# A change to a kernel

A Trainium2 kernel in Tile. Each change is traced through the code before it is run; then its result is given, and at the end why.

## The inputs

From the reference program:

~~~python
D_MODEL = 1024
BATCH = 1
SEQ = 128
DEPTH = 2
DEC_BATCH = 1
DEC_SEQ = 512
PAST_LEN = 128
GRID_W = 64
N_MIXERS = 2
N_ATTN_LAYERS = (DEPTH + 1) // 2
N_REC_LAYERS = DEPTH // 2
N_HEADS = 16
N_KV_HEADS = 4
HEAD_DIM = D_MODEL // N_HEADS
AXIS_DIM = HEAD_DIM // 2
ATTN_WIDTH = N_HEADS * HEAD_DIM
KV_WIDTH = N_KV_HEADS * HEAD_DIM
Q_BLOCK = 128
ROPE_THETA = 10000.0
REC_EXPAND = 128
N_REC_HEADS = D_MODEL // REC_EXPAND
REC_DK = REC_EXPAND
REC_DV = D_MODEL // N_REC_HEADS
REC_KEY_WIDTH = N_REC_HEADS * REC_DK
REC_VAL_WIDTH = N_REC_HEADS * REC_DV
CHUNK = 16
NORM_EPS = 1e-6
LN_EPS = 1e-5
DEEPNORM_ALPHA = (2.0 * DEPTH) ** 0.25
DEEPNORM_BETA = (8.0 * DEPTH) ** -0.25
kernel_name = "hybrid_gqa_hgrn2_diffusion_step"
_drawn_inputs = setup_inputs
def setup_inputs(seed: int = 0) -> dict:
    key = jax.random.key(seed)
    ks = jax.random.split(key, 20)
    f32 = jnp.float32
    attn_in_w = 2 * ATTN_WIDTH + 2 * KV_WIDTH
    rec_in_w = 3 * REC_KEY_WIDTH + 2 * REC_VAL_WIDTH
    return {
        'x_prompt': jax.random.normal(ks[0], (BATCH, SEQ, D_MODEL), f32),
        'x_sample': jax.random.normal(ks[1], (DEC_BATCH, DEC_SEQ, D_MODEL), f32),
        'cache_k': jax.random.normal(ks[2], (DEC_BATCH, N_ATTN_LAYERS, PAST_LEN, N_KV_HEADS, HEAD_DIM), f32),
        'cache_v': jax.random.normal(ks[3], (DEC_BATCH, N_ATTN_LAYERS, PAST_LEN, N_KV_HEADS, HEAD_DIM), f32),
        'state_rec': 0.5 * jax.random.normal(ks[4], (DEC_BATCH, N_REC_LAYERS, 2, N_REC_HEADS, REC_DK, REC_DV), f32),
        'c': jax.random.normal(ks[5], (DEC_BATCH, D_MODEL), f32),
        'c_ctx': jax.random.normal(ks[6], (D_MODEL,), f32),
        'ada_w': 0.3 * D_MODEL ** -0.5 * jax.random.normal(ks[7], (DEPTH, D_MODEL, 3 * D_MODEL), f32),
        'ada_b': 0.02 * jax.random.normal(ks[8], (DEPTH, 3 * D_MODEL), f32),
        'attn_w_in': D_MODEL ** -0.5 * jax.random.normal(ks[9], (N_ATTN_LAYERS, D_MODEL, attn_in_w), f32),
        'attn_q_gain': 1.0 + 0.05 * jax.random.normal(ks[10], (N_ATTN_LAYERS, HEAD_DIM), f32),
        'attn_k_gain': 1.0 + 0.05 * jax.random.normal(ks[11], (N_ATTN_LAYERS, HEAD_DIM), f32),
        'attn_w_out': DEEPNORM_BETA * ATTN_WIDTH ** -0.5 * jax.random.normal(ks[12], (N_ATTN_LAYERS, ATTN_WIDTH, D_MODEL), f32),
        'rec_w_in': D_MODEL ** -0.5 * jax.random.normal(ks[13], (N_REC_LAYERS, D_MODEL, rec_in_w), f32),
        'rec_lower_bounds': 0.1 * jax.random.normal(ks[14], (DEPTH, 2, REC_KEY_WIDTH), f32),
        'rec_norm_gain': 1.0 + 0.05 * jax.random.normal(ks[15], (N_REC_LAYERS, REC_DV), f32),
        'rec_w_out': DEEPNORM_BETA * REC_VAL_WIDTH ** -0.5 * jax.random.normal(ks[16], (N_REC_LAYERS, REC_VAL_WIDTH, D_MODEL), f32),
        'ln_gain': 1.0 + 0.05 * jax.random.normal(ks[17], (DEPTH, D_MODEL), f32),
        'ln_bias': 0.02 * jax.random.normal(ks[18], (DEPTH, D_MODEL), f32),
    }
def setup_inputs(seed=0):
    import zlib
    import numpy as np
    out = dict(_drawn_inputs(seed))
    spreads = {}
    factors = {'cache_k': 8.0,
     'cache_v': 8.0,
     'state_rec': 8.0,
     'attn_q_gain': 8.0,
     'attn_w_out': 5.79,
     'rec_norm_gain': 28.04}
    for name, (base, spread) in spreads.items():
        noise = np.random.default_rng([zlib.crc32(name.encode()), seed]).standard_normal(out[name].shape)
        drawn = base * np.exp(spread * noise) if base else spread * noise
        out[name] = jnp.asarray(drawn.astype(out[name].dtype))
    for name, factor in factors.items():
        out[name] = (out[name] * factor).astype(out[name].dtype)
    return out
~~~

## The kernel

This version passes the check below. Parts that the changes do not touch are left out, as marked.

~~~python
import math
from collections import deque
from contextlib import ExitStack, nullcontext
import numpy as np
import concourse.bass as bass
import concourse.tile as tile
from concourse import mybir
from concourse._compat import with_exitstack
F32 = mybir.dt.float32
F32R = mybir.dt.float32r
U8 = mybir.dt.uint8
AF = mybir.ActivationFunctionType
ALU = mybir.AluOpType
AX = mybir.AxisListType
P = 128
# ... lines 16 to 51 left out
class Side:
    def __init__(self, *items):
        self.items = list(items)
    def step(self):
        while self.items:
            ready = self.items[0][2:]
            if ready and not ready[0]():
                return False
            try:
                next(self.items[0][1])
                return True
            except StopIteration:
                self.items.pop(0)
        return False
    def until(self, name):
        while any(i[0] == name for i in self.items):
            assert self.step()
    def finish(self):
        while self.step():
            pass
def weave(main, side, ratio):
    acc = 0.0
    for _ in main:
        acc += ratio() if callable(ratio) else ratio
        while acc >= 1.0:
            acc -= 1.0
            side.step()
class Lane:
    def __init__(self):
        self.t, self.due, self.gens = 0.0, 0.0, deque()
    def add(self, gen):
        self.gens.append([gen, self.t])
    def step(self):
        gen, start = self.gens[0]
        gap = next(gen, None)
        if gap is None:
            self.gens.popleft()
            self.due = self.t
        elif start is None:
            self.due = max(self.due, self.t - SLIP) + gap
        else:
            self.due = max(self.t, start + gap)
            self.gens[0][1] = None
    def advance(self, dt):
        self.t += dt
        while self.gens and self.t >= self.due:
            self.step()
    def finish(self, left=0):
        while len(self.gens) > left:
            self.step()
def drain(gen):
    for _ in gen:
        pass
@with_exitstack
def hybrid_step(ctx: ExitStack, tc: tile.TileContext, a: dict, o: dict):
    nc = tc.nc
    PSUM = bass.MemoryType.PSUM
    def pool(name, bufs, **kw):
        return tc.tile_pool(name=name, bufs=bufs, **kw)
    const = ctx.enter_context(pool("const", 1))
    tiny = ctx.enter_context(pool("tiny", 4))
# ... lines 113 to 134 stand in the diff
    nc.scalar.dma_start(small, a["small"])
    sel = small[:, 16:18]
    adab = view(small, 18, [[3 * KT, 2], [KT, 3], [1, KT]])
    sil = const.tile([P, KT, 32], F32, name="sil")
    nc.vector.memset(sil, 0.0)
    warm = const.tile([P, 1], F32, name="warm")
    nc.scalar.activation(warm, sil[:, 0, 31:32], AF.Silu)
    nc.scalar.activation(sil[:, :, 0:2], view(small, 0, [[2, KT], [1, 2]]), AF.Silu)
    ident = const.tile([P, P], F32, name="ident")
    nc.vector.tensor_scalar(adab[:, :, 1, :], adab[:, :, 1, :], 1.0, None, ALU.add)
    identr = const.tile([P, P], F32R, name="identr")
    eps = const.tile([P, 1], F32, name="eps")
    nc.vector.memset(eps, NORM_EPS)
    mhalf = const.tile([P, NKV * TT], F32, name="mhalf")
    nc.vector.memset(mhalf, -0.5)
    gcol = [const.tile([P, 2 * KT], F32, name=f"gcol{i}") for i in range(2)]
    gated = [dram.tile([1, 2 * D], F32, name=f"gated{i}") for i in range(2)]
    shsc = [const.tile([P, 2, KT, 2], F32, name=f"shsc{i}") for i in range(2)]
    def rsqrt(out, in_, scale, eps):
        n = in_.shape[-1]
        t = tiny.tile([P, NKV * TT], F32, tag="rs", name="rs_t")
        nc.vector.tensor_scalar(t[:, :n], in_, scale, eps, ALU.mult, ALU.add)
        nc.gpsimd.tensor_tensor(out, t[:, :n], mhalf[:, :n], ALU.pow)
    ahead = deque()
    order = deque()
    def load(dst, src):
        ins = nc.sync.dma_start(dst, src)
        if len(order) >= len(rest) - 8:
            tc.keep_in_program_order(ins)
    def load_parts(dst, src, n):
        w = dst.shape[-1] // n
        for i in range(n):
            load(dst[:, i * w:(i + 1) * w], src[:, i * w:(i + 1) * w])
    def pump():
        while order:
# ... lines 170 to 182 left out
            ahead.append((src, raw))
# ... lines 184 to 197 left out
    def wtile(shape, dt, tag, name):
        ring = rings[turn[tag] % len(rings)]
        turn[tag] += 1
        return ring.tile(shape, dt, tag=tag, name=name)
    class Weights:
        def __init__(self, name, c, engs=None):
            self.h, self.l = [], []
            for i in range(2):
                hi = wtile([P, 1024], F32R, tag="whi", name="whi")
                lo = wtile([P, 1024], F32R, tag="wlo", name="wlo")
                split_piece(hi, lo, (name, c, i), engs and engs[i])
                self.h.append(hi[:].rearrange("p (k n) -> p k n", k=4))
                self.l.append(lo[:].rearrange("p (k n) -> p k n", k=4))
# ... lines 211 to 214 left out
    def take(src):
        pump()
        got, raw = ahead.popleft()
        assert got == src, (got, src)
        return raw
    rowp = ctx.enter_context(pool("rowp", 2))
    def ada_part(ps, i, raw, first=0, queued=False):
        for q in range(4):
            ins = nc.tensor.matmul(ps[32 * q:32 * q + 32, :CW], sil[:, 4 * i + q, :], raw[:, q * CW:(q + 1) * CW],
                                   start=(i == first), stop=(i != first))
            if queued and q == 0:
                tc.keep_in_program_order(ins)
        pump()
    def ada_mms(ps, layer, c, i):
        ada_part(ps, i, take((f"ada_w{layer}", c, i)))
    def ada_whole(ps, c):
        raw = take(("ada_w0", c))
        for i in range(2):
            ada_part(ps, i, raw[:, i * 1024:(i + 1) * 1024], 0, True)
    def ada_row(ps):
        row = rowp.tile([P, CW], F32, tag="row", name="row")
        nc.vector.tensor_copy(row, ps[:, :CW])
        return row
    def ada_out(layer, c, row):
        part, c4 = divmod(c, 4)
        lead = layer == 0 and part < 2
        ps = bank1("adaps2")
        for j in range(2):
            ins = nc.tensor.matmul(ps[:, 2 * j:2 * j + 2], row[:, j * P:(j + 1) * P], sel, start=True, stop=True)
            if lead and j == 0:
                tc.keep_in_program_order(ins)
        src = ps[:, :4].rearrange("p (a b) -> p a b", a=2)
        first = layer * 3 * KT + (c if lead else part * KT + 2 * c4)
        bias = view(small, 18 + first, [[KT if lead else 1, 2], [0, 2]])
        if lead:
            nc.vector.tensor_tensor(shsc[0][:, :, c, :], src, bias, ALU.add)
            return None
        if part < 2:
            nc.vector.tensor_tensor(shsc[layer][:, part, 2 * c4:2 * c4 + 2, :], src, bias, ALU.add)
            return None
        nc.vector.tensor_tensor(view(gcol[layer], 2 * c4, [[1, 2], [KT, 2]]), src, bias, ALU.add)
        return (lambda: gate_row(layer)) if c4 == 3 else None
# ... lines 257 to 264 left out
    def ada_gen(chunks):
        todo, last = None, None
        for l, c in chunks:
            ps = bank1("adaps")
            both = [take((f"ada_w{l}", c, i)) for i in range(2)]
            for i in (1, 0):
                ada_part(ps, i, both[i], 1)
            yield
            if last:
                last()
            last = todo and ada_out(*todo)
            yield
            todo = (l, c, ada_row(ps))
        if last:
            last()
        if todo:
            last = ada_out(*todo)
            yield
            if last:
                last()
                yield
# ... lines 286 to 307 left out
    PIECES = [(nh, i) for nh in range(2) for i in range(4)]
    OUT1 = [(nh, i) for i in range(4) for nh in range(2)]
    ADA = [(0, 8 + i) for i in range(4)] + [(1, i) for i in range(12)]
    ADA_AT = (0,) + ADA_CUT + (len(ADA),)
    ADA_B = [ADA[ADA_AT[n]:ADA_AT[n + 1]] for n in range(4)]
    def ada_pieces(part):
        return [p for l, c in part for p in pieces(f"ada_w{l}", c)]
    FIRST = set()
    for c in (0, 6, 7, 8, 9):
        order.extend(pieces("attn_w_in", c))
    for c in range(3):
        order.extend(pieces("attn_w_in", c + 1))
        order.extend(ada_pieces(ADA_B[c]))
    order.extend(("attn_w_out",) + p for p in PIECES[:2])
    order.extend(ada_pieces(ADA_B[3]))
    order.extend(("attn_w_out",) + p for p in PIECES[2:])
    order.extend(("rec_w_in", h, i) for h in range(RH) for i in range(5))
    order.extend(("rec_w_out", nh, i) for nh, i in OUT1)
    src = ("rec_w_out",) + OUT1[0]
    order.remove(src)
    order.insert(order.index(("rec_w_in", RH - 1, 3)), src)
    rest = list(order)
    gate = [None, None]
    left = ctx.enter_context(ExitStack())
    right = ctx.enter_context(ExitStack())
    def lpool(name, bufs):
        return left.enter_context(pool(name, bufs))
    def rpool(name, bufs):
        return right.enter_context(pool(name, bufs, side="right"))
    hp = lpool("hp", 1)
    hhi = hp.tile([P, KT, NT], F32R, tag="hhi", name="hhi")
    hlo = hp.tile([P, KT, NT], F32R, tag="hlo", name="hlo")
    gsp = lpool("gsp", 1)
    h32 = gsp.tile([P, KT, NT], F32, tag="gs", name="h32")
    gate[0] = gsp.tile([P, 2, D], F32, tag="gate", name="gate0")
    qtab = rpool("qtab", 1)
    cosq = qtab.tile([P, TS, HD], F32, name="cosq")
    sinq = qtab.tile([P, TS, HD], F32, name="sinq")
    gains = qtab.tile([P, 2, HD], F32, name="gains")
    qg, kg = gains[:, 0], gains[:, 1]
    r0 = ExitStack()
    raw0 = r0.enter_context(pool("raw0", 2, side="right"))
    pq = ExitStack()
    prep = pq.enter_context(pool("prep", 1))
# ... lines 352 to 358 stand in the diff
    def bank_any(name):
        if not pop:
            return bank1(name)[:]
        n = spin[0] % 6
        spin[0] += 1
        if n < 2:
            return bank2(name)[:, 0, :]
        return pop[0].tile([P, 512], F32, tag="po", name=name)[:] if n == 2 else bank1(name)[:]
    rtab = wa.enter_context(pool("rtab", 1))
    wpa = wa.enter_context(pool("wpa", 2))
    rings[:] = [wpb, wpa]
    cosk = rtab.tile([P, TS, HD], F32, name="cosk")
    sink = rtab.tile([P, TS, HD], F32, name="sink")
    with pool("xin", 1) as xin:
        idle = xin.tile([P, P], F32, name="idle")
        nc.gpsimd.memset(idle, 0.0)
        rope = xin.tile([P, 2, TS, HD], F32, name="rope")
        ck = prep.tile([P, CW], F32, tag="ck", name="ck")
        order.clear()
        lead = []
        for ft in range(KT):
            lead.append(("ada_w0", ft))
            if ft % 2 == 0 and ft:
                lead.append(("attn_kv", 0, ft // 2))
            lead.append(("load", h32[:, ft, :], a["xT"][:, ft, :]))
            if ft == 0:
                lead.append(("attn_kv", 0, 0))
            lead += {5: [("load", rope, a["rope"]), ("load", gains, a["gains"]), ("load", ident, a["ident"])],
                     6: [("load", ck, a["cache_k"])]}.get(ft, [])
        FIRST = {src for src in lead if src[0] != "load"}
        order.extend(lead + rest)
        def tables():
            nc.vector.tensor_copy(identr, ident)
            nc.vector.tensor_scalar(qg, qg, 1.0 / math.sqrt(HD), None, ALU.mult)
            for t, r, g in ((cosq, 0, qg), (sinq, 1, qg), (cosk, 0, kg), (sink, 1, kg)):
# ... lines 394 to 401 left out
        ps_idle = bank1("idle")
# ... lines 403 to 409 left out
        def kv_tiles():
            hi = wtile([P, 1024], F32R, tag="whi", name="kvhi")
            lo = wtile([P, 1024], F32R, tag="wlo", name="kvlo")
            wkv.append((hi, lo))
# ... lines 414 to 417 left out
        def lead_in_tile():
            pin = tc.keep_in_program_order
            hi, lo = kv_tiles()
            raw = take(("attn_kv", 0, 0))
# ... lines 422 to 458 left out
        for ft in range(KT):
            if ft == 1:
                kv_mms(0, range(3))
            ps = bank1("adaps")
# ... lines 463 to 465 left out
            row = ada_row(ps)
# ... lines 467 to 472 left out
            ada_out(0, ft, row)
# ... lines 474 to 487 left out
    r0.close()
# ... lines 489 to 510 left out
    def rms_apply(ps, n, rstd, off=0):
# ... lines 512 to 568 left out
            c0 = (tt0 + i) * P
            nc.scalar.copy(X[:, :, c0:c0 + P], pt[:].rearrange("p (a b) -> p a b", a=4))
        return back
    def tok_unit(w, tt0, n, name):
        ps = bank1(name)
        for i in range(n):
            yield from tok_gen(ps[:, i * CW:(i + 1) * CW], w, tt0 + i, hhi, hlo)
        return ps
    def q_gen(c, X):
        w = Weights("attn_w_in", c, (nc.vector, nc.vector))
        yield
        yield
        pend = None
        for tt0, n in UNITS:
            ps = yield from tok_unit(w, tt0, n, "qmm")
            rstd = rms_stat(ps, n)
            yield
            if pend:
                for i in range(pend[1]):
                    pend[0](i)
                    yield
            else:
                yield
            yield
            qn = rms_apply(ps, n, rstd)
            r = rope_apply(qn, tt0, n, cosq, sinq, qg)
            yield
            pend = (q_split(r, tt0, n, c % 2, X, bank1), n)
        yield
        yield
        yield
        for i in range(pend[1]):
            pend[0](i)
            yield
    xq = [rpool("xq0", 1)]
# ... lines 604 to 611 stand in the diff
        ws = {0: first_w}
        def settle():
            while backs:
                backs.popleft()()
        rk = rtab.tile([P, NKV * TT], F32, name="rk")
        def k_stats():
            ss = rtab.tile([P, NKV * TT], F32, name="ssk")
            for tt0, m in UNITS:
                t = kr[tt0] = rtab.tile([P, m * CW], F32, tag=f"kr{tt0}", name="kr")
                for i in range(m):
                    nc.scalar.activation(t[:, i * CW:(i + 1) * CW], acc[tt0 + i][:, :CW], AF.Square)
                nc.vector.tensor_reduce(ss[:, NKV * tt0:NKV * (tt0 + m)], t[:].rearrange("p (h d) -> p h d", d=HD), AX.X, ALU.add)
            rsqrt(rk, ss, 1.0 / HD, NORM_EPS)
        def k_norm():
            for tt0, m in UNITS:
                for i in range(m):
                    tt = tt0 + i
                    nc.vector.tensor_tensor(view(kr[tt0], i * CW, [[HD, NKV], [1, HD]]),
                                            acc[tt][:, :CW].rearrange("p (h d) -> p h d", d=HD),
                                            view(rk, NKV * tt, [[1, NKV], [0, HD]]), ALU.mult)
        def k_rope(n):
            tt0, m = UNITS[n]
            rope_apply(kr[tt0], tt0, m, cosk, sink, kg, kr[tt0])
            if tt0 == TS:
                nc.gpsimd.dma_start(o["new_k"], kr[tt0])
        def k_split(n):
            tt0, m = UNITS[n]
            backs.append(split_k(kr[tt0], m, P * (tt0 + 1)))
        def v_job(tt):
            (nc.scalar.copy, nc.vector.tensor_copy)[tt % 2](vv[:, tt + 1, :], acc[tt][:, CW:])
            if tt == TS:
                nc.gpsimd.dma_start(o["new_v"], vv[:, tt + 1, :])
        rq = rtab.tile([P, NKV * TT], F32, name="rq")
        def q_stats():
            ss = rtab.tile([P, NKV * TT], F32, name="ssq")
# ... lines 647 to 649 left out
        def q_job(n):
# ... lines 651 to 653 left out
            backs.append(lambda: [back(i) for i in range(m)])
        nc.gpsimd.dma_start(vv[:, 0, :], a["cache_v"])
        ws[6] = Weights("attn_w_in", 6, LEAD_LO)
        w = ws.pop(0)
        q0, kr = [], {}
        for n, (tt0, m) in enumerate(UNITS):
# ... lines 660 to 662 left out
            q0.append(ps)
# ... lines 664 to 673 left out
        later = [lambda n=n: q_job(n) for n in range(3)] + [lambda: backs.append(split_k(ck, 1, 0))]
        later += [lambda n=n: k_split(n) for n in range(3)]
        step = 0
        for ch in range(6, 10):
            if ch < 9:
                ws[ch + 1] = Weights("attn_w_in", ch + 1, LEAD_LO)
            w = ws.pop(ch)
            for mt in range(2):
                for j, (t0, t1) in enumerate(HALVES):
# ... lines 683 to 686 left out
                    if step % 2 or not later:
                        settle()
                    if step % 2 and later:
                        later.pop(0)()
# ... lines 691 to 699 left out
    later = []
    def defer(n, fn):
        if n == 0:
            fn()
        else:
            later.append([n, fn])
    def tick():
        due = [f for f in later if f[0] <= 1]
        later[:] = [f for f in later if f[0] > 1]
        for f in later:
            f[0] -= 1
        for _, fn in due:
            fn()
# ... lines 713 to 722 left out
    def prob_tile(name):
        ring = [p for p, n in probs for _ in range(n)]
        nprob[0] += 1
        p = ring[nprob[0] % len(ring)]
        return p.tile([P, NT], F32, tag="p", name=name, bufs=dict(probs)[p])
    def prompt_unit(c):
        st = {}
        def front():
            X = Xs[c]
            psc = bank2("pscp")
# ... lines 733 to 736 left out
            p = st["p"] = prob_tile("pp")
# ... lines 738 to 750 left out
        def trans():
            pt = bank1("ptp")
            for h in range(4):
                s = (h % 2 * 2 + h // 2) * P
                nc.tensor.transpose(pt[:, s:s + P], st["p"][:, h * P:(h + 1) * P], ident)
            st["s"] = keep_pt(pt, 512, nc.scalar.copy)
        def apply():
            pot = pop[0].tile([P, 512], F32, tag="po", name="potp")
            av_mms(pot, 5, c, [st["s"][:, j * CW:(j + 1) * CW] for j in range(2)], True, True)
            av_out(pot, gs[:, 2 * c:2 * c + 2, 512:])
        return c, [front], [trans, lambda: None], apply
    live = {}
    front_of = [0]
    back_of = [0]
    def sample_unit(c, h, qh):
        j = h % 2
        ps, pts = {}, {}
        def front(i):
            sc = bank2("sc")
# ... lines 770 to 781 left out
        def trans(k0, m):
            pt = bank1("pt")
# ... lines 784 to 790 left out
        def pair():
            mine = {k: live.pop(k) for k in list(live)}
            def apply():
                pot = pop[0].tile([P, 512], F32, tag="po", name="pot")
# ... lines 795 to 801 left out
    def att_gen(side):
        units = []
        for c in range(4):
            units.append(prompt_unit(c))
            units += [sample_unit(c, 2 * pr + j, qh) for pr in range(2) for qh in range(2) for j in range(2)]
        AHEAD = 2
        def fronts(u):
            if u >= len(units):
                return []
            c, fr = units[u][:2]
            front_of[0] = c
            side.until(f"q{c}")
            return list(fr)
        def run(f):
            f()
            tick()
        for u in range(AHEAD):
            for f in fronts(u):
                run(f)
                yield
        pending = []
        def flush():
            while pending:
                run(pending.pop(0))
                yield
        for u, (c, _, back, end) in enumerate(units):
            fr = fronts(u + AHEAD)
            for n, b in enumerate(back):
                run(b)
                yield
                if n == 1:
                    yield from flush()
                if n and fr:
                    run(fr.pop(0))
                    yield
            for f in fr:
                run(f)
                yield
# ... lines 840 to 848 stand in the diff
    wa.close()
    rings[:] = [wpb]
    sm = rpool("sm", 4)
    probs.append((sm, 4))
    xq.append(rpool("xq1", 1))
    lbr = const.tile([P, 2, 2, RH], F32, name="lbr")
    tc.keep_in_program_order(nc.scalar.dma_start(lbr, a["lb"]))
    lbt = const.tile([P, 2, RH], F32, name="lbt")
    omlb = const.tile([P, 2, RH], F32, name="omlb")
    mx = const.tile([P, 2, RH], F32, name="mx")
    nc.vector.tensor_tensor(mx, lbr[:, 0], lbr[:, 1], ALU.max)
    for i in range(2):
        nc.vector.tensor_tensor(lbr[:, i], lbr[:, i], mx, ALU.subtract)
    nc.scalar.activation(lbr, lbr, AF.Exp)
    nc.vector.tensor_tensor(mx, lbr[:, 0], lbr[:, 1], ALU.add)
    nc.vector.reciprocal(mx, mx)
    for i in range(2):
        nc.vector.tensor_tensor(lbr[:, i], lbr[:, i], mx, ALU.mult)
    nc.vector.tensor_tensor(lbt, lbr[:, 0], lbr[:, 1], ALU.add)
    nc.vector.tensor_tensor(lbt, lbt, lbr[:, 0], ALU.subtract)
    nc.vector.tensor_scalar(omlb, lbt, -1.0, 1.0, ALU.mult, ALU.add)
    wo = {}
    def wo_gen(layer, pieces, wpool):
        for nh, i in pieces:
            hi = wpool.tile([P, 1024], F32R, tag=f"wohi{nh}{i}", name="wohi")
            lo = wpool.tile([P, 1024], F32R, tag=f"wolo{nh}{i}", name="wolo")
            wo[nh, i] = tuple(t[:].rearrange("p (k n) -> p k n", k=2) for t in (hi, lo))
            split_piece(hi, lo, ("attn_w_out" if layer == 0 else "rec_w_out", nh, i), nc.vector)
            yield
    def split_act(dst_hi, dst_lo, src, eng=None):
        nc.scalar.copy(dst_hi, src)
        (eng or nc.vector).tensor_tensor(dst_lo, src, dst_hi.bitcast(F32), ALU.subtract)
    def split_gs(ks):
        for k in ks:
            split_act(hhi[:, k, :], hlo[:, k, :], gs[:, k, :])
            yield
    ws = ExitStack()
    woa, wr = [], []
    def prefetch_gen():
        wb.close()
        pq.close()
        wr.append(lpool("wr", 2))
        woa.append(ws.enter_context(pool("woa", 1)))
        yield from wo_gen(0, PIECES[:2], woa[0])
    def q_next(c):
        Xs[c] = xq[c % 2].tile([P, 4, NT], F32R, tag="X", name=f"X{c}")
        yield from q_gen(c, Xs[c])
    def mixed(q, ada):
        owed = 0.0
        for _ in q:
            yield
            owed += MIX
            while owed >= 1.0:
                owed -= 1.0
                if next(ada, True) is None:
                    yield
        yield from ada
    for c in range(1, 4):
        side.items.append((f"q{c}", mixed(q_next(c), ada_gen(ADA_B[c - 1])), lambda c=c: front_of[0] >= c - 1))
    side.items.append(("w", prefetch_gen()))
    def last_gen(ada):
        splits = split_gs(range(6))
        for n, _ in enumerate(ada):
            yield
# ... lines 913 to 927 stand in the diff
    lnp = cs.enter_context(pool("lnp", 1, side="right"))
    wob = cs.enter_context(pool("wob", 1, side="right"))
    def out_mms(ps, tt, nh, ghi, glo, ks=range(KT), cols=slice(0, 512), queued=False):
        t = slice(tt * P, (tt + 1) * P)
        for k in ks:
            hi, lo = (w[:, k % 2, cols] for w in wo[nh, k // 2])
            ins = nc.tensor.matmul(ps, ghi[:, k, t], hi, start=(k == 0), stop=False)
            if queued and k == ks[0]:
                tc.keep_in_program_order(ins)
            nc.tensor.matmul(ps, ghi[:, k, t], lo, start=False, stop=False)
            nc.tensor.matmul(ps, glo[:, k, t], hi, start=False, stop=(k == KT - 1))
    class Norm:
        def __init__(self, layer, tt, ps=None, parts=2):
            self.layer, self.tt, self.w = layer, tt, D // parts
            self.two_pass = layer == 1 and tt < TS
            if layer == 0:
                ps = bank2("outp")
            self.ps = ps and [ps[:, nh, :] for nh in range(2)]
            if layer == 0:
                self.x = lnp.tile([P, D], F32, tag="x", name="x", bufs=2)
                nc.gpsimd.dma_start(self.x, xd[tt])
            else:
                self.x = resid.pop(tt)
            self.y = lnp.tile([P, D], F32, tag="y", name="y", bufs=2)
            self.st = tiny.tile([P, parts, 6], F32, tag=f"st{parts}", name="st")
        def part(self, n, ps):
            s = slice(n * self.w, (n + 1) * self.w)
            y = self.y[:, s]
            g = gate[self.layer][:, 1 if self.tt == TS else 0, s]
            nc.vector.tensor_tensor(y, ps, g, ALU.mult)
            nc.vector.scalar_tensor_tensor(y, self.x[:, s], ALPHA, y, ALU.mult, ALU.add)
            if not self.two_pass:
                nc.vector.bn_stats(self.st[:, n, :], y)
        def finish(self):
            x, y = self.x, self.y
# ... lines 963 to 967 left out
            nc.vector.bn_aggr(mv, self.st[:].rearrange("p a b -> p (a b)"))
            rsqrt(rstd, mv[:, 1:2], 1.0, LN_EPS)
            for nh in range(2):
                s = slice(nh * 512, (nh + 1) * 512)
                if self.layer == 0:
                    nc.vector.tensor_scalar(y[:, s], y[:, s], mv[:, 0:1], rstd, ALU.subtract, ALU.mult)
                else:
                    nc.vector.scalar_tensor_tensor(x[:, s], y[:, s], mv[:, 0:1], lng[:, s], ALU.subtract, ALU.mult)
                    nc.vector.scalar_tensor_tensor(x[:, s], x[:, s], rstd, lnb[:, s], ALU.mult, ALU.add)
                    (nc.sync, nc.scalar)[nh].dma_start(yd[self.tt][:, s], x[:, s])
# ... lines 978 to 1000 left out
    def h1_tile(tt, y):
        s = 1 if tt == TS else 0
        pt = bank2("h1t")
# ... lines 1004 to 1006 left out
        for nh in range(2):
            h = lnp.tile([P, 512], F32, tag="h", name="h1", bufs=2)
            for f in range(4):
                ft = 4 * nh + f
                src, dst = pt[:, nh, f * P:(f + 1) * P], h[:, f * P:(f + 1) * P]
# ... lines 1012 to 1016 left out
            f = slice(4 * nh, 4 * nh + 4)
# ... lines 1018 to 1021 left out
    def proj_gen(h, H, first):
        loc, wvg = {}, []
        def tiles():
            H["A"] = g2.tile([P, 4 * NT], F32, tag="A", name="A")
# ... lines 1026 to 1038 left out
        def load_q(i, spare=None):
            w = load(i + 2, spare)
            loc[i] = [bank2("rps")] + [t.rearrange("p (k n) -> p k n", k=KT) for t in w]
        def load_vg(spare):
            for i in range(2):
                wvg.append([t.rearrange("p (k n) -> p k n", k=4) for t in load(i, spare if i else None)])
        def vg_mms(tt):
            if tt % 4 == 0:
                loc["vg", tt // 4] = bank2("vgps")
# ... lines 1048 to 1089 left out
            s2 = g1.tile([P, NT], F32, tag="s2", name="s2")
            nc.scalar.activation(halves(s2[:]), pv, AF.Sigmoid, scale=-1.0)
            nc.scalar.activation(A[:, ko:ko + NT], s2, AF.Copy, scale=om)
            with tc.high_priority() if h == RH - 1 and d else nullcontext():
                nc.vector.tensor_tensor(A[:, qo:qo + NT], q, T[:, fo:fo + NT], ALU.mult)
            if d == 1:
                kd = loc["kd"] = g1.tile([P, NT], F32, tag="s2", name="kd")
                nc.vector.tensor_tensor(kd, A[:, KF:KF + NT], A[:, KB:KB + NT], ALU.add)
        load_vg(None if first else gsp)
        if first:
            yield 0.0
        else:
            load_q(0)
        for tt in range(TS):
            yield from vg_mms(tt)
        if first:
            load_q(0, g2)
        yield from vg_mms(TS)
        lane.finish(1)
        tiles()
        evac_vg()
        for i in range(3):
            if i:
                load_q(i)
            yield from mms(i, 0)
            yield from mms(i, 1)
            evac(i)
        H["q"], H["kd"] = loc["q"], loc["kd"]
        yield 0.0
    lane = Lane()
    H = {}
    first = proj_gen(0, H, True)
    next(first)
    norms = {}
    for tt, nh in ((0, 0), (1, 0), (0, 1), (1, 1), (2, 0), (2, 1), (3, 0), (3, 1), (4, 0), (4, 1)):
# ... lines 1125 to 1130 stand in the diff
            with tc.high_priority() if tt == TS else nullcontext():
                norms[tt].finish()
            if tt > 1:
                h1_tile(tt - 1, norms[tt - 1].y)
            elif tt == 1:
                h1_tile(0, norms[0].y)
    for n in range(8):
        if n == 4:
            h1_tile(TS, norms[TS].y)
        next(first)
    cs.close()
    ws.close()
    ghi = hp.tile([P, KT, NT], F32R, tag="hhi", name="ghi")
    glo = hp.tile([P, KT, NT], F32R, tag="hlo", name="glo")
    cs = ExitStack()
    g2 = cs.enter_context(pool("g2", 2, side="right"))
    gx = ExitStack()
    g1 = gx.enter_context(pool("g1", 1, side="right"))
    ngain = h1p.tile([P, 1], F32, name="ngain")
    nc.scalar.dma_start(ngain, a["norm_gain"])
    masks = h1p.tile([P, 5, 32], U8, name="masks")
    mst = g1.tile([P, 5, 32], F32, tag="kt", name="mst")
    nc.scalar.dma_start(mst, a["masks"])
    nc.vector.tensor_copy(masks, mst)
    held = []
    def gla_gen(h, H, last=False):
        A, T, v, g = H["A"], H["T"], H["v"], H["g"]
        S = g1.tile([P, 2, TS, P], F32, tag="S", name="S")
        nc.scalar.dma_start(S[:, 0, 0, :], a["state"][0, h])
        nc.scalar.dma_start(S[:, 1, TS - 1, :], a["state"][1, h])
        Tb = g1.tile([P, NT], F32, tag="Tb", name="Tb")
        cur, nxt = T, Tb
        def kcopy(w, tag):
            nb = NT // (2 * w)
            kc = g1.tile([P, NT], F32, tag=tag, name="kc")
# ... lines 1166 to 1208 left out
        for lev in (0, 2, 4):
# ... lines 1210 to 1218 left out
            pair = bank2("lv")
# ... lines 1220 to 1223 left out
            else:
                wider = pair if last else bank2("lw")
# ... lines 1226 to 1259 left out
        kp = bank2("kp")
# ... lines 1261 to 1266 left out
        sp = bank2("sp")
# ... lines 1268 to 1282 left out
        op = bank2("op")
# ... lines 1284 to 1290 left out
        on = g1.tile([P, NT], F32, tag="on", name="on")
# ... lines 1292 to 1303 left out
        pt = bank2("oT")
# ... lines 1305 to 1312 left out
        if h == RH - 2:
            held.append(low)
# ... lines 1315 to 1317 left out
    class Residual:
        def __init__(self):
            self.todo = deque((n, tt) for n in range(4) for tt in range(TT))
            self.live = []
            self.gb = None
        def load(self, n, tt):
# ... lines 1324 to 1329 left out
            t = g1.tile([P, CW], F32, tag="rx", name="rx", bufs=2)
            pin(nc.gpsimd.dma_start(t, x1d[tt][:, c]))
            self.live.append((t, x1a[tt][:, c]))
        def step(self):
            pin = tc.keep_in_program_order
            for t, dst in self.live:
                pin(nc.gpsimd.tensor_tensor(t, t, self.gb[0], ALU.mult))
                pin(nc.gpsimd.tensor_tensor(t, t, self.gb[1], ALU.add))
                pin(nc.gpsimd.dma_start(dst, t))
            self.live = []
            for _ in range(2):
                if self.todo and not (self.live and self.todo[0][1] == 0):
                    self.load(*self.todo.popleft())
    residual = Residual()
    outs = {}
    wh = lpool("wh", 1)
    whole = []
    def wo_tiles(n):
        if n == 0:
            w = gsp.tile([P, 2, 1024], F32R, tag="gate", name="w1")
            return [w[:, 0, :], w[:, 1, :]]
        if n == 1:
            return [wr.tile([P, 1024], F32R, tag=t, name=t)[:] for t in ("whi", "wlo")]
        if n == 2:
            return [wh.tile([P, 1024], F32R, name=f"wh{i}")[:] for i in range(2)]
        if n == 3:
            return [wh.tile([P, 1024], F32R, name="wh2")[:], g2.tile([P, 1024], F32R, tag="T", name="wh3")[:]]
        if n == 4:
            for pl, t, nm in ((gsp, "gs", "w2"), (h1p, "h1lo", "w3")):
                w = pl.tile([P, 5, 1024], F32R, tag=t, name=nm)
                whole.extend([w[:, i, :], w[:, i + 1, :]] for i in (0, 2))
        return whole[n - 4]
    def wo_split(n):
        hi, lo = wo_tiles(n)
        split_piece(hi, lo, ("rec_w_out",) + OUT1[n], nc.vector, n > 3)
        wo[OUT1[n]] = tuple(t.rearrange("p (k n) -> p k n", k=2) for t in (hi, lo))
    def out_part(tt, ks):
        if tt not in outs:
            outs[tt] = bank2("outp")
        for k in ks:
            for nh in range(2):
                out_mms(outs[tt][:, nh, :], tt, nh, ghi, glo, [k], queued=(k, nh) == (ks[0], 0))
    for h in range(RH):
        H = {} if h else H
        for n, dt in enumerate(proj_gen(h, H, False) if h else first):
            lane.advance(dt)
            if h == RH - 1 and n in (12, 19, 20, 21):
                wo_split((12, 19, 20, 21).index(n))
        if h == RH - 1:
            out_part(0, (0, 1))
            out_part(1, (0,))
        lane.add(gla_gen(h, H, h == RH - 1))
    while residual.todo or residual.live:
        residual.step()
    while len(lane.gens) > 2:
        lane.step()
    assert len(lane.gens) == 2
    def tail_gen():
        yield
        out_part(1, (1,))
        lane.finish(1)
        out_part(0, (2,))
        yield
        out_part(0, (3,))
        out_part(1, (2, 3))
        gate[1] = g2.tile([P, 2, D], F32, tag="A", name="gate1")
        gate_load(1)
        yield
        held.pop()()
        yield
        out_part(2, (0, 1))
        yield
        wo_split(4)
        yield
        out_part(2, (2, 3))
        wo_split(5)
        yield
        out_part(0, (4,))
        yield
        wo_split(6)
        out_part(1, (4,))
        yield
        wo_split(7)
        out_part(0, (5,))
        out_part(1, (5,))
        yield
        out_part(2, (4, 5))
        out_part(0, (6,))
        out_part(1, (6,))
        yield
        out_part(2, (6,))
        yield
    resid = {}
    def load_resid(tt):
        resid[tt] = rawp.tile([P, D], F32, tag="raw", name="x1")
        tc.keep_in_program_order(nc.gpsimd.dma_start(resid[tt], x1a[tt]))
    for tt in range(3):
        load_resid(tt)
    side = Side(("t", tail_gen()))
    weave(lane.gens[-1][0], side, SIDE_T)
    side.finish()
    gx.close()
    ls = ExitStack()
    lnp = ls.enter_context(pool("lnp1", 1, side="right"))
    ln1 = g2.tile([P, 2, D], F32, tag="A", name="ln1")
    lng, lnb = ln1[:, 0, :], ln1[:, 1, :]
    for t, nm in ((lng, "ln_g"), (lnb, "ln_b")):
        nc.scalar.dma_start(t, a[nm][1:2, :].to_broadcast((P, D)))
    for tt in range(TT):
        parts = 4 if tt == TS else 2
        norm = Norm(1, tt, outs.get(tt), parts)
        if tt in outs:
            for nh in range(2):
                out_mms(norm.ps[nh], tt, nh, ghi, glo, [KT - 1])
            for nh in range(2):
                norm.part(nh, norm.ps[nh])
        else:
            w = D // parts
            for n in range(parts):
                nh, c = divmod(n * w, 512)
                ps = bank2("outp")[:, 0, :w]
                out_mms(ps, tt, nh, ghi, glo, cols=slice(c, c + w))
                norm.part(n, ps)
        norm.finish()
        if tt + 3 < TT:
            load_resid(tt + 3)
    ls.close()
# ... lines 1457 to 1463 stand in the diff
    rows = np.repeat(np.arange(n // GRID_W, dtype=np.float32), GRID_W)
    cols = np.tile(np.arange(GRID_W, dtype=np.float32), n // GRID_W)
    ax = HD // 2
    inv = (1.0 / (np.float32(ROPE_THETA) ** (np.arange(0, ax, 2, dtype=np.float32) / np.float32(ax)))).astype(np.float32)
    ar, ac = rows[:, None] * inv[None, :], cols[:, None] * inv[None, :]
    cos = np.cos(np.concatenate([ar, ar, ac, ac], axis=-1))
    sin = np.sin(np.concatenate([ar, -ar, ac, -ac], axis=-1))
    rope = np.stack([cos, sin]).astype(np.float32).reshape(2, TS, P, HD).transpose(2, 0, 1, 3)
    sel = np.zeros((P, 2), np.float32)
    for q in range(4):
        sel[32 * q + np.arange(2), np.arange(2)] = 1.0
    i, j = np.arange(P)[:, None] % 32, np.arange(32)[None, :]
    masks = [i == j] + [(i // (2 * h) == j // (2 * h)) & (i // h != j // h) for h in (2, 4, 8, 16)]
    masks = np.stack(masks, axis=1).astype(np.float32)
    return {"ident": np.eye(P, dtype=np.float32), "rope": rope, "sel": sel, "masks": masks}
def _chunks(w, c=CW):
    k, n = w.shape
    return w.reshape(k // P, P, n // c, c).transpose(2, 1, 0, 3).reshape(n // c, P, -1)
def _layout(inputs):
    g = {k: np.asarray(v) for k, v in inputs.items()}
    r = _constants()
    r["xs"], r["xp"] = g["x_sample"][0], g["x_prompt"][0]
    x = np.concatenate([r["xs"], r["xp"]])
    r["xT"] = x.reshape(NT, KT, P).transpose(2, 1, 0)
    cond = np.stack([g["c"][0], g["c_ctx"]]).reshape(2, KT, P).transpose(2, 1, 0)
    w0 = g["ada_w"][0]
    w0 = np.concatenate([w0[:, :2 * D].reshape(D, 2, KT, P).transpose(0, 2, 1, 3).reshape(D, 2 * D), w0[:, 2 * D:]], axis=1)
    r["ada_w0"], r["ada_w1"] = _chunks(w0), _chunks(g["ada_w"][1])
    adab = g["ada_b"].reshape(2, 3, KT, P).transpose(3, 0, 1, 2)
    r["small"] = np.concatenate([cond.reshape(P, -1), r.pop("sel"), adab.reshape(P, -1)], axis=1)
    r["attn_w_in"], r["attn_w_out"] = _chunks(g["attn_w_in"][0]), _chunks(g["attn_w_out"][0], 512)
    r["rec_w_out"] = _chunks(g["rec_w_out"][0], 512)
    w = _chunks(g["rec_w_in"][0], P).reshape(5, RH, P, KT, P)
    vg = np.stack([w[3], w[4]], axis=3).reshape(RH, P, 2 * D)
    r["rec_w_in"] = np.concatenate([vg] + [w[i].reshape(RH, P, D) for i in range(3)], axis=2)
# ... lines 1499 to 1506 left out
    return {k: np.ascontiguousarray(v) for k, v in r.items()}
def kernel(**inputs):
    import concourse.bacc as _bacc
    from concourse.bass_utils import run_bass_kernel_spmd as _run
    nc = _bacc.Bacc("TRN2", target_bir_lowering=False, num_devices=1, dynamic_dma_scratch_size=4096)
    arrays, a, o = {}, {}, {}
    for name, v in _layout(inputs).items():
        arrays[f"in_{name}"] = v
        a[name] = nc.dram_tensor(f"in_{name}", v.shape, mybir.dt.from_np(v.dtype), kind="ExternalInput").ap()
    for name, shape in _OUTS.items():
# ... lines 1517 to 1524 left out
~~~

## The check

Each version is built for the chip and then run in the instruction-level simulator with its race detector on. The run must end, and the outputs must be finite and agree with the reference within bounds. A version can fail by a data race, a semaphore race, a deadlock, NaN or inf, wrong values, a read of memory that it has not written, or a refusal by the build. The simulator fills memory that was never written with NaN and refuses most reads of bytes that still belong to an earlier tile. Tile gives a tile its slot at its first write; tiles of one tag take their slots in the order in which the code first writes them, while other ready work may be reordered; a deadlock over slots is found when the kernel is built.

## Change 1, to the kernel above

~~~diff
--- before.py
+++ after.py
@@ -113,22 +113,18 @@
     rawp = ctx.enter_context(pool("rawp", 6))
     dram = ctx.enter_context(pool("dram", 1, space=bass.MemoryType.DRAM))
     pools = {}
+    turns = [0]
     def bank2(name):
-        return pools["b2"].tile([P, 2, 512], F32, tag="b2", name=name)
+        ring = [pools[k] for k in ("b2", "b2b") if k in pools]
+        turns[0] += 1
+        return ring[turns[0] % len(ring)].tile([P, 2, 512], F32, tag="b2", name=name)
     def bank1(name):
         if "b1" not in pools:
             return bank2(name)[:, 0, :]
         return pools["b1"].tile([P, 512], F32, tag="b1", name=name)
-    class Phase:
-        def __init__(self, n2, n1):
-            self.st = ExitStack()
-            if n2:
-                pools["b2"] = self.st.enter_context(pool("b2", n2, space=PSUM))
-            pools.pop("b1", None)
-            if n1:
-                pools["b1"] = self.st.enter_context(pool("b1", n1, space=PSUM))
-        def close(self):
-            self.st.close()
+    banks = ctx.enter_context(ExitStack())
+    ph = banks.enter_context(ExitStack())
+    pools["b1"] = ph.enter_context(pool("b1", 3, space=PSUM))
     blk = tc.block(name="lead", schedule_with_timeline_sim=True)
     blk.__enter__()
     small = const.tile([P, 66], F32, name="small")
@@ -352,7 +348,6 @@
     wb = ExitStack()
     wpb = wb.enter_context(pool("wpb", 2))
     wa = ExitStack()
-    ph = Phase(0, 3)
     pst = ExitStack()
     pacc = pst.enter_context(pool("pacc", 1, space=PSUM))
     spin = [0]
@@ -604,8 +599,8 @@
     Xs = {0: xq[0].tile([P, 4, NT], F32R, tag="X", name="X0")}
     def open_rest():
         pst.close()
-        pools["b2"] = ph.st.enter_context(pool("b2", 2, space=PSUM))
-        pop.append(ph.st.enter_context(pool("pop", 1, space=PSUM)))
+        pools["b2"] = banks.enter_context(pool("b2", 2, space=PSUM, side="right"))
+        pop.append(ph.enter_context(pool("pop", 1, space=PSUM)))
     pop = []
     def lead_in(att):
         backs = deque()
@@ -840,9 +835,8 @@
             back_of[0] = c
             if end:
                 pending.append(end if len(back) == 2 else end())
-        yield from flush()
-        while later:
-            tick()
+        ending.extend(pending)
+    ending = []
     side = Side()
     att = att_gen(side)
     lead_in(att)
@@ -913,15 +907,27 @@
             if n % 2:
                 next(splits, None)
         yield from splits
-    side.items.append(("a", last_gen(ada_gen(ADA_B[3])), lambda: back_of[0] == 3))
+    side.items.append(("a", last_gen(ada_gen(ADA_B[3][:-1])), lambda: back_of[0] == 3))
     weave(att, side, lambda: SIDE_B[len(side.items) < 2])
     side.finish()
+    blk.__exit__(None, None, None)
+    last_c = ADA_B[3][-1]
+    ps = bank1("adaps")
+    both = [take((f"ada_w{last_c[0]}", last_c[1], i)) for i in range(2)]
+    for i in (1, 0):
+        ada_part(ps, i, both[i], 1)
+    last_row = ada_row(ps)
+    for f in ending:
+        f()
+    while later:
+        tick()
     ph.close()
+    pools.pop("b1")
     right.close()
     wr = wr[0]
     rings[:] = [wr]
-    blk.__exit__(None, None, None)
-    ph = Phase(4, 0)
+    pools["b2b"] = banks.enter_context(pool("b2b", 2, space=PSUM))
+    turns[0] = 1
     h1p = rpool("h1p", 1)
     h1lo = h1p.tile([P, KT, NT], F32R, tag="h1lo", name="h1lo")
     cs = ExitStack()
@@ -1125,6 +1131,8 @@
         if nh == 0:
             norms[tt] = Norm(0, tt)
         out_mms(norms[tt].ps[nh], tt, nh, hhi, hlo)
+        if (tt, nh) == (1, 1):
+            ada_out(*last_c, last_row)()
         with tc.high_priority() if tt < 2 else nullcontext():
             norms[tt].part(nh, norms[tt].ps[nh])
         if nh == 1:
@@ -1457,7 +1465,7 @@
     cs.close()
     right.close()
     left.close()
-    ph.close()
+    banks.close()
 _OUTS = {"yp": (128, 1024), "ys": (512, 1024), "new_k": (128, 256), "new_v": (128, 256), "new_s": (2, RH, P, P)}
 def _constants():
     n = TS * P
~~~

### Trace

1. Hunks in order.
 - `bank2` picks a pool from `("b2", "b2b")` by `turns[0] % len(ring)`. `Phase` goes, `banks` and `ph` are exit stacks, and `b1` (3 banks) opens at once.
 - `ph = Phase(0, 3)` is removed.
 - `open_rest` puts `b2` (2 tiles of 2 banks) into `banks` with `side="right"`, and `pop` into `ph`.
 - `att_gen` hands its last `pending` to `ending`.
 - The last chunk of `ADA_B[3]` leaves `ada_gen`. `blk` exits earlier, and the chunk's matmuls, `ada_row` and the ending closures follow it. `b1` is popped, `b2b` (2 tiles of 2 banks) opens, and `turns[0] = 1`.
 - `ada_out(*last_c, last_row)()` runs at `(tt, nh) == (1, 1)`.
 - `banks.close()` replaces the last `ph.close()`.

2. PSUM room. Attention phase: `b1` 3 + `pop` 1 + `b2` 2×2 = 8 banks, the same sum as before. After `ph.close()` `b1` and `pop` return 4 banks and `b2b` takes 2×2 = 4, again 8. Is a pool closed under a younger one? `b2` is younger than `b1` and outlives it, but it stands on the right side, while `b1` and `pop` are on the left with `pop` above `b1`. `ph` unwinds `pop`, then `b1`. At the end `banks` unwinds `b2b`, `b2`, and an already empty `ph`. The stack order holds.

3. `bank2` before `open_rest`: would `ring` be empty and the modulo fail? `bank_any` returns `bank1` while `not pop`, and `bank1` finds `b1`. The printed lead-in uses `bank1`. In the attention phase the ring has length one, so any turn gives `b2`.

4. The moved chunk. `ADA` ends in `(1, 11)`. `take` demands queue order: `order` holds the pieces of `ADA_B[3]` after the first two `attn_w_out` pieces and before `PIECES[2:]`. Side items `w` and `a` consume the former and `side.finish()` ends them, so the next source is `("ada_w1", 11, 0)`, as asked. `both` is multiplied i = 1 then 0 with `first` = 1: the start flag falls on i = 1, the stop flag on i = 0. `last_row` is in `rowp`, opened in `ctx`, and is written before `ph.close()`.

5. `ada_out(1, 11, last_row)`: `divmod(11, 4)` = (2, 3), so `gcol[1]` is written and the function returns `lambda: gate_row(1)`, which is callable. With `b1` popped, `bank1` yields `bank2(name)[:, 0, :]`; the slice `ps[:, :4]` is valid on it. The gate of layer 1 is read by `gate_load(1)` in `tail_gen`, much later. The body of `gate_row` is left out.

6. The ending closures. Does `split_gs(range(6))` read `gs` too early? The last units have c = 3 and write `gs` indices 6 and 7, outside range(6). `ending` runs after `side.finish()` but before `ph.close()`, so `pop[0]` and `b1` live. Deferred functions are drained by `while later: tick()`. No printed buffer of theirs closes earlier. This closes.

7. The split of one four-slot tag into two two-slot tags. Before, a request could take any of four slots. Now the request is bound to one pool by its turn: with `turns[0] = 1` the first call makes 2, so `b2`, then `b2b`, `b2`, `b2b`. Norm 0 is `b2`, norm 1 `b2b`, and the ada tile `b2`: two tiles in `b2`, which fit. The question is whether three tiles held for long leave a later request bound to the full pool.

8. The last head. After the projection of head RH-1 the code runs `out_part(0, (0, 1))` and `out_part(1, (0,))`. Each calls `bank2("outp")`, with consecutive turns, so `outs[0]` and `outs[1]` lie in different pools, say X and Y. They accumulate k = 0..7 and are released only after `norm.part` in the final loop, once k = `KT - 1` is added.

9. `tail_gen`: on the fifth resumption it reaches `out_part(2, (0, 1))`, whose first matmul takes a slot for `outs[2]`. That tile goes to one of the pools, call it Z; Z now holds two `outs` tiles, both live until the final loop. The other pool has one free slot. In the old version the same state left one free slot that any request could use.

10. Requests of the last `gla_gen`, woven with that side: `bank2("lv")` for each lev in (0, 2, 4), then `kp`, `sp`, `op` and `oT`, at least seven. `wider = pair if last else bank2("lw")` saves one tile on the last head, which fits one free slot during the levels. After `outs[2]` in Z, the next call takes the other pool and reuses the free slot; the call after that has turn parity Z and finds both slots held.

11. Can Z be released? `outs[0]` to `outs[2]` need `out_mms(..., [KT - 1])`, which reads `ghi[:, 7, :]`, written by the last head after its `oT` transposes. Those need the blocked tile or come behind it. So the blocked request waits for a release that waits for its own result. This is a cycle over slots, unless at most one gla request follows `outs[2]`. `SIDE_T` and the yields of `gla_gen` are left out, so the placement is not printed; but `tail_gen` has about ten further resumptions after `outs[2]`, and four of the seven requests stand behind the levels, so a placement after `op` is unlikely.

12. A second place with the same shape: `proj_gen` allocates `vgps` at tt = 0 and tt = 4 and evacuates in `evac_vg()` after `lane.finish(1)`. Gla requests fall between, so the parity of the two `vgps` tiles is not fixed. If both fall in one pool, that pool is full while `lane.finish(1)` issues gla requests with alternating parity. A request there waits for an evacuation that comes later in code. `loc[0]` takes its slot only at its first write in `mms`, so it does not add to this count.

13. Weighing. Space, names, weight order and the gate of layer 1 hold in the printed lines. The slot cycle of steps 9 to 11 would be found at build on every schedule in which two gla requests follow `outs[2]`, and step 12 gives it earlier chances. Races are not indicated, since Tile orders the pool reuse. The forecast is a deadlock over the slots of `b2` and `b2b`, with the unprinted weave ratio as the main doubt.

Verdict before the run: it deadlocks (chance of passing: 27 in 100).

### Result

The version deadlocked.

~~~text
DeadlockException: Deadlock detected!
Tile ln1_9795 (needed by I-9796, InstDMACopy from kernel.py::1445) is waiting for a slot of tag 'A' of pool 'g2' (bufs=2); all of that tag's slots are held by A_8943, gate1_9483.
Tile kp_9673 (needed by I-9674, InstMatmult from kernel.py::1271) is waiting for a slot of tag 'b2' of pool 'b2b' (bufs=2); all of that tag's slots are held by outp_9371, outp_9541.
If the tiles on a line above must be live at the same time, raise bufs= for their tag or give some of them another tag.
  line 1527, in kernel: with tile.TileContext(nc) as tc:
~~~

## Trying a fix

Steps 8 to 11 found this fault. Pool `b2b` holds `outp_9371`, one of the first two `outs`, and `outp_9541`, which is `outs[2]`; the turn sends `kp_9673` there although `b2` keeps one slot for passing tiles. The wait of `ln1_9795` behind `A_8943` follows. The full pool must leave the ring.

~~~diff
--- before.py
+++ after.py
@@ -1351,4 +1351,5 @@
     residual = Residual()
     outs = {}
+    shut = {}
     wh = lpool("wh", 1)
     whole = []
@@ -1375,4 +1376,7 @@
         if tt not in outs:
             outs[tt] = bank2("outp")
+            if len(outs) == 3:
+                full = ("b2", "b2b")[turns[0] % 2]
+                shut[full] = pools.pop(full)
         for k in ks:
             for nh in range(2):
@@ -1437,4 +1441,5 @@
     weave(lane.gens[-1][0], side, SIDE_T)
     side.finish()
+    pools.update(shut)
     gx.close()
     ls = ExitStack()
~~~

After `outs[2]` every request of the last head goes to the pool with one lasting tile, so one slot circulates, as in the version before the change. Turns up to `outs[2]` stay as in the failed run, which placed those tiles. After the weave both pools return, and later `outp` requests follow the releases in code order. PSUM room is unchanged. The doubt is a value fault or race in the moved gate chunk, which the deadlock would have hidden. Chance of passing: 84 in 100.

The patched version passed the check.

The run confirms that one slot of `b2` carries the requests after `outs[2]`, and that the moved gate chunk brings no fault that the check finds; the patched version was not run on a chip. The patch cures the fault for the check and gives up no part of the change: only the full pool is shut, until the weave ends. The `vgps` tiles of step 12 still go by the counter; this passed and needs no mending here. No run tested `pools.update(shut)` alone.

## Why change 1 failed

A request bound to one pool cannot use another pool's free slot. The rule comes from the code and the message: `bank2` picks by `ring[turns[0] % len(ring)]`, whatever is free. Before the change, `Phase(4, 0)` gave one pool of four slots, so three lasting `outp` tiles left one slot for any request.

On a chip. The build stops while the instructions are being ordered, so no program exists and nothing reaches a chip.

The trace in hindsight. The forecast was right. Steps 8 to 11 decided it, and they hold.

Step 11 is loose where it says "about ten further resumptions after `outs[2]`": eight yields follow `out_part(2, (0, 1))`, so there are eight further resumptions, counting the one that ends the generator. The cycle argument survives.

The weave placement in step 11 rested on left-out yields and `SIDE_T`. The result settles it: a request right behind the levels was the one that blocked. The second place, in step 12, is not reported. The patched version still alternates there and built, so no deadlock arises from it in that version.

To carry over. When one slot ring is split into pools chosen by a call counter, count the long-lived tiles per pool and check whether a later request can be bound to a full pool while another has a free slot. It is a deadlock where the release of the full pool's tiles depends on that request, and only a wait where it does not.
